# A change to a kernel

A Trainium2 kernel in raw Bass. Each change is traced through the code before it is run; then its result is given, and at the end why.

## The inputs

From the reference program:

~~~python
D_MODEL = 1024
BATCH = 1
SEQ = 512
DEPTH = 2
N_MIXERS = 3
BLOCK = 128
ROPE_THETA = 500000.0
ROPE_FRAC = 4
EPS = 1e-6
NEG_INF = -1e30
A_HEADS = 8
A_QK_DIM = 128
A_ROPE_DIM = A_QK_DIM // ROPE_FRAC
A_NOPE_DIM = A_QK_DIM - A_ROPE_DIM
A_V_DIM = 128
A_KV_RANK = 256
IDX_HEADS = 16
IDX_DIM = 64
TOPK_MAX = 256
B_HEADS = 16
B_KV_HEADS = 4
B_HEAD_DIM = 64
B_WINDOW = 128
C_HEADS = 8
C_HEAD_DIM = 128
C_BRANCHES = ((128, 1), (512, 4), (2048, 16))
MEM_LEN = 256
MEM_HEADS = 4
MEM_HEAD_DIM = 64
MEM_WIDTH = MEM_HEADS * MEM_HEAD_DIM
D_FF = 2816
CONV_WIDTH = 3
MIX_WIDTH = 1024
OUT_IN = MIX_WIDTH + MEM_WIDTH
A_SPLITS = (A_HEADS * A_QK_DIM, A_KV_RANK, A_ROPE_DIM, IDX_HEADS * IDX_DIM, IDX_DIM, IDX_HEADS, MEM_WIDTH)
B_SPLITS = (B_HEADS * B_HEAD_DIM, B_KV_HEADS * B_HEAD_DIM, B_KV_HEADS * B_HEAD_DIM, MEM_WIDTH)
C_SPLITS = (C_HEADS * C_HEAD_DIM, C_HEADS * C_HEAD_DIM, C_HEADS * C_HEAD_DIM, MEM_WIDTH)
N_A = len(range(0, DEPTH, N_MIXERS))
DEPTH_2 = 1
def setup_inputs(seed=0):
    out = dict(first_inputs(seed))
    for name, value in second_inputs(seed + 1).items():
        if name != "x":
            out[name + "_2"] = value
    return out
def setup_inputs(seed=0):
    import zlib
    import numpy as np
    out = dict(_drawn_inputs(seed))
    spreads = {}
    factors = {'g_mem': 8.0,
     'a_kv_norm': 8.0,
     'b_sinks': 22.042,
     'f_conv_b': 3.744,
     'b_mod_2': 3.682,
     'g_pre1_2': 3.705,
     'g_post1_2': 4.058,
     'g_pre2_2': 2.72,
     'g_post2_2': 4.01,
     'sink_2': 8.0,
     'conv_b_2': 25.784,
     'g_ffn': 3.285}
    for name, (base, spread) in spreads.items():
        noise = np.random.default_rng([zlib.crc32(name.encode()), seed]).standard_normal(out[name].shape)
        drawn = base * np.exp(spread * noise) if base else spread * noise
        out[name] = __import__('jax').numpy.asarray(drawn.astype(out[name].dtype))
    for name, factor in factors.items():
        out[name] = (out[name] * factor).astype(out[name].dtype)
    return out
~~~

## The kernel

This version passes the check below. Parts that the changes do not touch are left out, as marked.

~~~python
import math
from contextlib import ExitStack
import numpy as np
import concourse.bass as bass
from concourse import mybir
F32 = mybir.dt.float32
F32R = mybir.dt.float32r
I32 = mybir.dt.int32
ALU = mybir.AluOpType
ACT = mybir.ActivationFunctionType
AX = mybir.AxisListType
P = 128
S = 512
ROWT = S // P
D = 1024
DC = D // P
MEM = 256
# ... lines 18 to 26 left out
IDX_HEADS = 16
KV_RANK = 256
# ... lines 29 to 43 left out
def constants():
# ... lines 45 to 51 left out
    put("ident", np.eye(P, dtype=np.float32))
# ... lines 53 to 62 left out
    d = p % 64
    inv = np.float32(10000.0) ** (-(2.0 * (d % 16)).astype(np.float32) / np.float32(32))
    at = np.where((d < 32)[:, None], (s // 64)[None, :], (s % 64)[None, :]).astype(np.float32)
    ang = at * inv[:, None]
    sgn = np.where(d % 32 < 16, -1.0, 1.0)[:, None]
    axial = np.stack([np.cos(ang), np.sin(ang) * sgn], 1).astype(np.float32)
    i = np.arange(S)
    ang = 2 * np.pi * ((i[:, None] * i[None, :]) % S) / S
    rows = np.concatenate([np.cos(ang), -np.sin(ang)], 1) / math.sqrt(S * P)
# ... lines 72 to 78 stand in the diff
          ("b_in", 7, 2048, [2, 4, 2, 2, 2, 2, 2]), ("b_out", 8, 1280, 1),
          ("up10", HALF, 2048, 2), ("dn10", 8, HALF * P, 1), ("up11", HALF, 2048, 2), ("dn11", 8, HALF * P, 1),
          ("ctx", 1, 2048, 3),
          ("c_in", 13, 2048, [2, 2, 5] + [2] * 10),
          ("merge", 4, 2048, 4), ("c_out", 4, 2048, 2),
          ("up20", HALF, 2048, 2), ("dn20", 8, HALF * P, 1), ("up21", HALF, 2048, 2), ("dn21", 8, HALF * P, 1)]
def units(w, width):
    k, n = w.shape
    return w.reshape(k // P, P, n // width, width).transpose(2, 1, 0, 3).reshape(n // width, P, -1)
def lay_out(x):
# ... lines 89 to 92 left out
    q, ckv, kr, qi, ki, wi, qm = np.split(a, np.cumsum([1024, 256, 32, 1024, 64, 16]).tolist(), axis=1)
    misc = np.concatenate([kr, wi, np.zeros((D, 80), np.float32), ki, ki], 1)
    w["a_in"] = units(np.concatenate([ckv, misc, qi, q, qm], 1), 256)
    w["mod"] = x["w_mod_2"][0].T.reshape(24, 2, P, D).transpose(0, 2, 1, 3).reshape(24, P, 2 * D)
    uk = x["a_w_uk"][0]
    w["uk"] = units(np.concatenate([np.zeros((KV_RANK, 8, 32), np.float32), uk], 2).reshape(KV_RANK, 1024), 1024)
    w["uv"] = units(x["a_w_uv"][0].reshape(KV_RANK, 1024), 1024)
# ... lines 100 to 103 left out
    bq = b[:, :1024].reshape(D, 16, 64)[:, pair16].reshape(D, 1024)
    w["b_in"] = units(np.concatenate([b[:, 1024:1536], bq, b[:, 1536:]], 1), 256)
    bo = x["b_w_out"][0]
    w["b_out"] = units(np.concatenate([bo[:1024].reshape(16, 64, D)[pair16].reshape(1024, D), bo[1024:]]), P)
    ups = [x["f_w_up"][0], x["f_w_up"][1], x["w_up_2"][0]]
    downs = [x["f_w_down"][0], x["f_w_down"][1], x["w_down_2"][0]]
    for l in range(3):
        up = ups[l].reshape(DC, P, 2, FC, P).transpose(3, 1, 0, 2, 4).reshape(FC, P, 2048)
# ... lines 112 to 138 left out
class Phase:
# ... lines 140 to 142 left out
        self.split = split
        self.done = None
        self.free = None
    def before(self, u):
        return sum(self.tiles[:u]) if isinstance(self.tiles, list) else u * self.tiles
# ... lines 148 to 150 left out
class Chain:
    def __init__(self, eng, sem):
        self.eng, self.sem, self.n, self.off = eng, sem, 0, 0
    def step(self, ins):
        ins.then_inc(self.sem, 1)
        self.n += 1
        self.eng.wait_ge(self.sem, self.off + self.n)
# ... lines 158 to 177 left out
def program(nc, wdram, params_d, const_d, axial_d, rows_d, x_d, mem_d, ctx_d, cond_d, pos_d, out_d):
    ctx = ExitStack()
    with ctx:
        def sem(name):
            return ctx.enter_context(nc.semaphore(name))
# ... lines 183 to 185 left out
        XT = at("xT", 0, [DC, S])
        HH, HL = at("h_hi", 16, [10, S], F32R), at("h_lo", 36, [10, S], F32R)
        RAW = [at(f"raw{i}", 56 + 8 * i, [2048]) for i in range(2)]
        HI = [at(f"w_hi{i}", 72 + 8 * i, [2048], F32R) for i in range(2)]
        LO = [at(f"w_lo{i}", 88 + 8 * i, [2048], F32R) for i in range(2)]
        R = 104
        MEMT = at("memT", R, [DC, MEM])
        MEMH, MEML = at("mem_hi", R + 16, [DC, MEM], F32R), at("mem_lo", R + 24, [DC, MEM], F32R)
        AQ = at("a_q", R, [8, S])
        AQI, AK = at("a_q_idx", R + 16, [8, S]), at("a_k", R + 16, [8, S])
        CKV, KIDX, KROPE = at("c_kv", R + 32, [2, S]), at("k_idx", R + 36, [S]), at("k_rope", R + 38, [S])
        AV = at("a_v", R + 32, [ROWT, 1024])
        PICK = at("picked", R + 48, [3, S])
        CH, CL = at("c_hi", R + 56, [2, S], F32R), at("c_lo", R + 60, [2, S], F32R)
        WIDX = at("w_idx", R + 54, [ROWT, IDX_HEADS])
        QM = at("q_mem", R + 184 - 104 + 10, [2, S])
        GH, GL = at("g_hi", R, [HALF, S], F32R), at("g_lo", R + 22, [HALF, S], F32R)
        MODW, COND = [at(f"mod_w{i}", R + 44 + 8 * i, [2, D]) for i in range(2)], at("conditions", R + 60, [2, D])
# ... lines 204 to 207 left out
        GA, GF = at("gate_a", R, [8, S]), at("gate_f", R + 16, [8, S])
        CQ, FT = at("c_q", R + 32, [4, S]), at("f_t", R + 40, [4, S])
# ... lines 210 to 217 left out
        DFT = at("dft_rows", R + 64, [ROWT, 1024])
        T = at("work", R + 80, [7, S])
        TW = at("work_flat", R + 80, [7 * S])
# ... lines 221 to 233 left out
        ps = ctx.enter_context(nc.psum_tensor("psum", [P, 8 * S], F32))
        def bank(b, a=0, z=S):
            return ps[:, b * S + a:b * S + z]
        def par(name, k, n=1):
            return PRM[:, PCOL[name] + k:PCOL[name] + k + n]
        def cst(name, n=1, off=0):
            return CST[:, CCOL[name] + off:CCOL[name] + off + n]
        PH, land, split = {}, 0, 0
        for name, n, size, tiles in STREAM:
            ph = PH[name] = Phase(name, n, size, tiles, land, split)
            ph.done, ph.free = sem(f"{name}_done"), sem(f"{name}_read")
# ... lines 245 to 248 left out
        raw_landed = [sem("raw_landed0"), sem("raw_landed1")]
        hi_ready, lo_ready = sem("w_hi_ready"), sem("w_lo_ready")
        NORMS = {}
        nb = sc = 0
        for i, (name, nch, rows, splits) in enumerate([
                ("mem", 8, MEM, True), ("mix0", 8, S, True), ("ckv", 2, S, True), ("ffn0", 8, S, True),
                ("mix1", 8, S, True), ("ffn1", 8, S, True), ("final", 8, S, False), ("ctx", 8, MEM, True),
                ("pre1", 8, S, True), ("post1", 8, S, False), ("pre2", 8, S, True), ("post2", 8, S, False)]):
# ... lines 257 to 259 left out
        square_ready, square_used, root_ready = sem("square_ready"), sem("square_used"), sem("root_ready")
        scaled_ready, h_hi_ready, h_ready = sem("scaled_ready"), sem("h_hi_ready"), sem("h_ready")
        x_ready = sem("x_ready")
# ... lines 263 to 285 left out
        a_range = add_steps(
            [dict(nh=1, nk=(t + 1) * P, mask=cst("le", P) if t == 0 else PICK[:, t - 1, 0:(t + 1) * P],
                  scale=128 ** -0.5, sink=None,
# ... lines 289 to 302 left out
        def c_step(c, j, t):
            rows = slice(64 * j, 64 * j + 64)
# ... lines 305 to 307 left out
            kx = [CKX[rows, b * P:(b + 1) * P] for b in range(2)]
# ... lines 309 to 311 left out
            elif t == ROWT - 1:
# ... lines 313 to 316 left out
            return dict(nh=1, nk=n * P, mask=cst(mask, n * P), scale=0.125, sink=par("sink_c", 2 * c + j, 1),
                        qk=[(b * P, q, ks[b]) for b in range(n)], pv=[vs], out=[(64 * j, 64, t)])
        c_range = add_steps([c_step(c, j, t) for c in range(4) for j in range(2) for t in range(ROWT)],
                            2 * ROWT, [whole(c, CO) for c in range(4)])
# ... lines 321 to 323 left out
        def wide(s):
            return 640 if s >= c_range[0] else S
# ... lines 326 to 332 left out
        scores_done, max_ready, exp_done, p_ready = sem("scores_done"), sem("max_ready"), sem("exp_done"), sem("p_ready")
        turned_done, turned_ready, pv_done = sem("turned_done"), sem("turned_ready"), sem("pv_done")
        o_hi_ready, o_ready = sem("o_hi_ready"), sem("o_ready")
        def flushed(rng):
            return steps[rng[1] - 1]["flush"] + 1
        load_const, load_x, load_mem = sem("load_const"), sem("load_x"), sem("load_mem")
        load_ctx, load_tab = sem("load_ctx"), sem("load_tables")
        ones_ready, tables_ready = sem("ones_ready"), sem("tables_ready")
# ... lines 341 to 346 stand in the diff
        f1_done, f1_ready, f2_done, f2_hi, four_ready = (sem(n) for n in (
            "f1_done", "f1_ready", "f2_done", "f2_hi_ready", "four_ready"))
        gates_ready = sem("gates_ready")
        m_ready, m_hi, m_lo = sem("m_ready"), sem("m_hi_ready"), sem("m_lo_ready")
        vec_steps, act_steps = sem("vector_steps"), sem("scalar_steps")
        out_landed = sem("out_landed")
        block = ctx.enter_context(nc.Block())
        @block.sync
        def _(sp):
# ... lines 356 to 359 left out
            for ph in order:
                def load(i, j, ph=ph):
                    slot = (ph.land + j) % 2
                    if isinstance(i, int) and i == 0:
                        occupant_read(ph.land + j)
                    else:
                        sp.wait_ge(lo_ready, 2 * i + (j - 1 + ph.split))
                    u = 2 * i + j
                    src = wdram[ph.name][u] if isinstance(u, int) else \
                        wdram[ph.name][bass.ds(u, 1), :, :].rearrange("a p n -> p (a n)")
                    sp.dma_start(RAW[slot][:, 0:ph.size], src).then_inc(raw_landed[slot], 16)
                each_unit(sp, ph.n, load)
            for c in range(DC):
                sp.wait_ge(x_ready, XR["post2"] + c + 1)
                sp.dma_start(out_d[:, c, :], XT[:, c, :]).then_inc(out_landed, 16)
            sp.wait_ge(out_landed, 16 * DC)
        @block.gpsimd
        def _(pool):
            pool.memset(ONES[:], 1.0).then_inc(ones_ready, 1)
            for ph in order:
                def low(i, j, ph=ph):
                    slot = (ph.split + j) % 2
                    pool.wait_ge(hi_ready, 2 * i + (j + ph.split + 1))
                    nc.gpsimd.tensor_tensor(LO[slot][:, 0:ph.size], RAW[slot][:, 0:ph.size],
                                            HI[slot][:, 0:ph.size].bitcast(F32), ALU.subtract).then_inc(lo_ready, 1)
                each_unit(pool, ph.n, low)
        @block.scalar
        def _(act):
            chain = Chain(act, act_steps)
            def hi_unit(ph, i, j):
                slot = (ph.split + j) % 2
                act.wait_ge(raw_landed[slot], i * 16 + 16 * ((ph.land + j) // 2 + 1))
                if not isinstance(i, int) or i > 0:
                    act.wait_ge(ph.done, ph.before(2 * i + j - 1))
                elif ph.split + j >= 2:
                    g = ph.split + j - 2
                    q = max((q for q in order if q.split <= g), key=lambda q: q.split)
                    act.wait_ge(q.done, q.before(g - q.split + 1))
                nc.scalar.activation(HI[slot][:, 0:ph.size], RAW[slot][:, 0:ph.size], ACT.Copy).then_inc(hi_ready, 1)
            def next_hi(ph, i, j):
                if isinstance(i, int) and 2 * i + j == ph.n - 1:
                    k = order.index(ph) + 1
                    if ph.name != "a_in" and k < len(order):
                        hi_unit(order[k], 0, 0)
                elif j == 0:
                    hi_unit(ph, i, 1)
                else:
# ... lines 407 to 420 stand in the diff
                nc.scalar.activation(T[:, 2, 0:rows], bank(4, 0, rows), ACT.Sqrt, bias=cst("eps"),
                                     scale=1.0 / width).then_inc(root_ready, 1)
                if free is not None:
# ... lines 424 to 431 stand in the diff
            def attend(rng, between=None):
                lo, hi = rng
                def exps(s):
                    st, W = steps[s], steps[s]["nk"]
                    act.wait_ge(max_ready, s + 1)
                    if st["mask"] is None and s >= 3:
                        act.wait_ge(turned_done, s - 2)
                    for n in range(st["nh"]):
                        sm = TW[:, probs_at(s) + n * W:probs_at(s) + (n + 1) * W]
                        src = sm if st["mask"] is not None else ps[:, scores_at(s, n):scores_at(s, n) + W]
                        last = nc.scalar.activation(sm, src, ACT.Exp, bias=ST[:, s % 2, 2 + n:3 + n], scale=st["scale"],
# ... lines 443 to 447 left out
                def turned(s):
                    W = steps[s]["nk"] * steps[s]["nh"]
                    act.wait_ge(turned_done, s + 1)
# ... lines 451 to 453 left out
                    ins = nc.scalar.activation(TW[:, d:d + min(W, S)], bank(6, 0, min(W, S)), ACT.Copy)
                    if W > S:
                        a0 = scores_at(s, 1) + S - P
                        ins = nc.scalar.activation(TW[:, d + S:d + W], ps[:, a0:a0 + P], ACT.Copy)
                    ins.then_inc(turned_ready, 1)
                def flush(s):
# ... lines 460 to 462 left out
                    src = bank(7) if len(out.shape) == 2 else bank(7).rearrange("p (h n) -> p h n", h=4)
                    nc.scalar.activation(out, src, ACT.Copy).then_inc(o_hi_ready, 1)
# ... lines 465 to 476 left out
            def ffn_up(ph, first):
                def body(i, j):
                    next_hi(ph, i, j)
                    act.wait_ge(conv_ready, 2 * i + (j + 1 + first))
                    nc.scalar.activation(T[:, 2 + j, :], T[:, j, :], ACT.Silu).then_inc(silu_ready, 1)
                each_unit(act, ph.n, body)
            act.dma_start(MEMT[:], mem_d).then_inc(load_mem, 16)
            act.dma_start(CST[:], const_d).then_inc(load_const, 16)
# ... lines 485 to 521 stand in the diff
                W = (t + 1) * P
                for h in range(IDX_HEADS):
                    act.wait_ge(idx_done, n + 1)
                    if n >= 2:
                        act.wait_ge(idx_summed, n - 1)
                    nc.scalar.activation(T[:, n % 2, 0:W], bank(4 + n % 3, 0, W), ACT.Relu).then_inc(relu_ready, 1)
                    for tile in range(finished(FILL_IDX, n - 1) if n else 0, finished(FILL_IDX, n)):
                        if tile % 2:
                            hi_split(ph.split + 8 + tile // 2)
                    n += 1
            for c in range(2):
                act.wait_ge(ph.done, ph.before(10) + c + 1)
                nc.scalar.activation(QM[:, c, :], bank(c), ACT.Copy).then_inc(qkv_ready, 1)
            hi_split(ph.split + 12)
            uk, uv = PH["uk"], PH["uv"]
            for h in range(8):
                act.wait_ge(uk.done, h + 1)
                nc.scalar.activation(AK[:, h, :], bank(h % 4), ACT.Copy).then_inc(uk.free, 1)
                act.wait_ge(uk.free, h + 1)
                nc.scalar.activation(AK[0:32, h, :], KROPE[0:32, :], ACT.Copy).then_inc(qkv_ready, 1)
            act.wait_ge(qkv_ready, 11)
            for n in range(8):
                act.wait_ge(uv.done, n + 1)
                nc.scalar.activation(AV[:, n // 2, (n % 2) * S:(n % 2 + 1) * S], bank(n % 4), ACT.Copy).then_inc(uv.free, 1)
# ... lines 546 to 575 left out
            for u in range(3):
                next_hi(ph, u // 2, u % 2)
                if u == 1:
                    for t in range(ROWT):
                        act.wait_ge(ph.done, ph.before(1) + t + 1)
                        nc.scalar.activation(BV[:, t, :], bank(4 + t, 0, 256), ACT.Copy).then_inc(qkv_ready, 1)
            hi_split(ph.split + 4)
            def b_between(k):
                for tile in range(min(finished(FILL_B, k - 1) if k else 0, 8), min(finished(FILL_B, k), 8)):
                    if tile >= 6:
                        act.wait_ge(ph.done, ph.before(6) + tile - 5)
                        nc.scalar.activation(QM[:, tile - 6, :], bank(tile - 6), ACT.Copy).then_inc(qkv_ready, 1)
                    if tile % 2 and tile < 6:
                        hi_split(ph.split + 5 + tile // 2)
            attend(b_all, b_between)
            stream_only(PH["b_out"])
            norm("ffn1", lambda k: XT[:, k, :], lambda k: [(PH["b_out"].free, k + 1)], free=[(PH["b_out"].done, 8)])
            ffn(1, 22)
            act.wait_ge(o_ready, flushed(bm_range))
            act.dma_start(AXC[:], axial_d[:, 0, :]).then_inc(load_tab, 16)
            act.dma_start(AXS[:], axial_d[:, 1, :]).then_inc(load_tab, 16)
            act.wait_ge(PH["dn11"].done, 8)
            act.dma_start(CTXT[:], ctx_d).then_inc(load_ctx, 16)
            norm("final", lambda k: XT[:, k, :], lambda k: [(PH["dn11"].free, k + 1)])
            norm("ctx", lambda k: CTXT[:, k, :], lambda k: [(load_ctx, 16), (x_ready, 8)], free=[])
            ph = PH["ctx"]
            next_hi(ph, 0, 0)
            act.wait_ge(ph.done, 1)
            nc.scalar.activation(CKX[:], bank(0, 0, MEM), ACT.Copy).then_inc(ph.free, 1)
            for t in range(2):
                act.wait_ge(ph.done, t + 2)
                nc.scalar.activation(CVX[:, t, :], bank(1 + t, 0, P), ACT.Copy).then_inc(ph.free, 1)
            norm("pre1", lambda k: XT[:, k, :], lambda k: [(x_ready, XR["final"] + k + 1)], free=[(ph.done, 3)])
            ph = PH["c_in"]
            for u in range(3):
                next_hi(ph, u // 2, u % 2)
                if u == 2:
                    for t in range(ROWT):
                        act.wait_ge(ph.done, ph.before(2) + t + 2)
# ... lines 615 to 620 stand in the diff
                    if tile < 4:
                        dst = FT[:, tile, :]
                    else:
                        dst = (GA if tile < 12 else GF)[:, (tile - 4) % 8, :]
                    nc.scalar.activation(dst, bank(tile % 2), ACT.Copy).then_inc(ph.free, 1)
                    if tile % 2 and tile // 2 < 9:
# ... lines 627 to 637 stand in the diff
                    if g >= 2:
                        act.wait_ge(f2_done, g - 1)
                    nc.scalar.activation(F1[g % 2][:, 2 * t2:2 * t2 + 2, :],
# ... lines 641 to 646 stand in the diff
                for c in range(2):
                    m = 2 * u + c
                    act.wait_ge(m_ready, m + 1)
                    nc.scalar.activation(MH[:, m, :], T[:, 4 + m % 2, :], ACT.Copy).then_inc(m_hi, 1)
            stream_only(PH["c_out"])
            norm("post1", lambda k: Y[:, k, :], lambda k: [(PH["c_out"].free, k + 1)])
            norm("pre2", lambda k: XT[:, k, :], lambda k: [(x_ready, XR["post1"] + k + 1)], free=[(PH["c_out"].done, 8)])
            ffn(2, 44)
            norm("post2", lambda k: Y2[:, k, :], lambda k: [(PH["dn21"].free, k + 1)])
        @block.vector
        def _(v):
            chain = Chain(v, vec_steps)
            step = chain.step
            def norm(name, src, gain, shift=None, dst=(HH, HL), into=None):
                i, nch, rows, b, s = NORMS[name]
                v.wait_ge(root_ready, i + 1)
                step(nc.vector.reciprocal(T[:, 3, 0:rows], T[:, 2, 0:rows]))
                def low(k):
                    v.wait_ge(h_hi_ready, s + k + 1)
                    nc.vector.tensor_tensor(dst[1][:, k, 0:rows], T[:, 4 + k % 2, 0:rows],
                                            dst[0][:, k, 0:rows].bitcast(F32), ALU.subtract).then_inc(h_ready, 1)
                for k in range(nch):
                    if into is not None:
                        out = src(k) if into == "self" else T[:, 4 + k % 2, 0:rows]
                        ins = nc.vector.scalar_tensor_tensor(out=out, in0=src(k), scalar=gain(k), in1=T[:, 3, 0:rows],
                                                             op0=ALU.mult, op1=ALU.mult)
                        if into == "self":
                            ins.then_inc(x_ready, 1)
                        else:
                            step(ins)
                            nc.vector.tensor_tensor(XT[:, k, :], XT[:, k, :], out, ALU.add).then_inc(x_ready, 1)
                        continue
                    t = T[:, 4 + k % 2, 0:rows]
                    if k >= 2:
                        v.wait_ge(h_ready, s + k - 1)
                    ins = nc.vector.scalar_tensor_tensor(out=t, in0=src(k), scalar=gain(k), in1=T[:, 3, 0:rows],
                                                         op0=ALU.mult, op1=ALU.mult)
                    if shift is not None:
                        step(ins)
                        ins = nc.vector.tensor_scalar(t, t, shift(k), None, ALU.add)
                    ins.then_inc(scaled_ready, 1)
                    if k >= 1:
                        low(k - 1)
                if into is None:
                    low(nch - 1)
            ropes = []
            def rope(src, dst, cos, sin, half, done, count, n=P, swapped=None):
# ... lines 694 to 703 left out
                nc.vector.tensor_tensor(dst, dst, sw, ALU.add).then_inc(done, 1)
            def attend(rng, between=None):
                lo, hi = rng
                def maxes(s):
# ... lines 708 to 711 left out
                    if s >= 3:
                        v.wait_ge(turned_done, s - 2)
                    o = ST[:, s % 2, :]
                    for n in range(st["nh"]):
                        src = ps[:, scores_at(s, n):scores_at(s, n) + W]
                        if st["mask"] is None:
                            ins = nc.vector.tensor_reduce(o[:, n:n + 1], src, AX.X, ALU.max)
                        else:
                            ins = nc.vector.tensor_tensor_reduce(
# ... lines 721 to 724 left out
                    if st["sink"] is None:
                        nc.vector.tensor_scalar(o[:, 2:2 + nh], o[:, 0:nh], -st["scale"], None, ALU.mult).then_inc(max_ready, 1)
                    else:
                        step(nc.vector.scalar_tensor_tensor(out=o[:, 8:8 + nh], in0=o[:, 0:nh], scalar=st["scale"],
                                                            in1=st["sink"], op0=ALU.mult, op1=ALU.max))
                        nc.vector.tensor_scalar(o[:, 2:2 + nh], o[:, 8:8 + nh], -1.0, None, ALU.mult).then_inc(max_ready, 1)
                def probs(s):
# ... lines 732 to 737 left out
                    for n in range(nh):
                        sm = TW[:, probs_at(s) + n * W:probs_at(s) + (n + 1) * W]
                        ins = nc.vector.tensor_scalar(sm, sm, o[:, 10 + n:11 + n], None, ALU.mult)
                    ins.then_inc(p_ready, 1)
                def flush(s):
# ... lines 743 to 745 left out
                    src = bank(7) if len(out.shape) == 2 else bank(7).rearrange("p (h n) -> p h n", h=4)
                    nc.vector.tensor_tensor(out, src, hi_part.bitcast(F32), ALU.subtract).then_inc(o_ready, 1)
# ... lines 748 to 759 left out
            def mod_unit(u):
# ... lines 761 to 763 left out
                for c in range(2):
                    for w in range(2 if u < 8 else 1):
                        ins = nc.vector.tensor_tensor_reduce(TW[:, 4 * S:4 * S + D], MODW[u % 2][:, c, :], COND[:, w, :],
                                                             1.0, 0.0, ALU.mult, ALU.add, MODV[:, 2 * u + c, w:w + 1])
                        if c == 1 and (w == 1 or u >= 8):
                            ins.then_inc(mod_used, 1)
# ... lines 770 to 787 left out
            def ffn_up(ph, l, h, first, before):
# ... lines 789 to 792 left out
                def body(i, j):
# ... lines 794 to 805 left out
                    for k, sft in rest:
                        o, s_ = (slice(sft, S), slice(0, S - sft)) if sft > 0 else (slice(0, S + sft), slice(-sft, S))
                        ins = nc.vector.scalar_tensor_tensor(out=t[:, o], in0=a[:, s_], scalar=w(k), in1=t[:, o],
                                                             op0=ALU.mult, op1=ALU.add)
                        if k == rest[-1][0]:
                            ins.then_inc(conv_ready, 1)
# ... lines 812 to 816 left out
                    nc.vector.tensor_tensor(g, b, T[:, 2 + j, :], ALU.mult).then_inc(ph.free, 1)
# ... lines 818 to 821 left out
            def ffn(l, dst, modes):
                for h in range(2):
                    before = [(PH[f"dn{l}0"].done, 8)] if h else []
                    ffn_up(PH[f"up{l}{h}"], l, h, (2 * l + h) * HALF, before)
                    residual(PH[f"dn{l}{h}"], dst, modes[h])
            norm("mem", lambda k: MEMT[:, k, :], lambda k: par("g_mem", k), dst=(MEMH, MEML))
            norm("mix0", lambda k: XT[:, k, :], lambda k: par("g_mix", k))
# ... lines 829 to 834 left out
            v.wait_ge(h_ready, 16)
            step(nc.vector.tensor_copy(T[:, 0, :], POS[:]))
            for n, (name, quarter) in enumerate((("32", True), ("32", False), ("16", True), ("16", False))):
                ang, turns, red = T[:, 1, :], T[:, 2, :], T[:, 3 + n, :]
                step(nc.vector.tensor_scalar(ang, T[:, 0, :], cst("inv" + name), None, ALU.mult))
# ... lines 840 to 842 left out
                for k, c in enumerate((C1, C2, C3)):
                    step(nc.vector.scalar_tensor_tensor(out=red if k else red, in0=turns, scalar=-c, in1=red if k else ang,
                                                        op0=ALU.mult, op1=ALU.add))
                if quarter:
                    step(nc.vector.tensor_scalar(red, red, math.pi / 2, None, ALU.add))
                nc.vector.tensor_scalar(red, red, PI, -PI, ALU.min, ALU.max).then_inc(angle_ready, 1)
            v.wait_ge(tables_ready, 4)
            for k, (tab, name) in enumerate(((S32, "32"), (S16, "16"))):
                nc.vector.tensor_scalar(tab[:], tab[:], cst("sgn" + name), None, ALU.mult).then_inc(tables_ready, 1)
            v.wait_ge(tables_ready, 6)
            ph = PH["a_in"]
            v.wait_ge(ph.free, 2)
            v.wait_ge(ph.done, ph.before(1) + 1)
            rope(bank(2)[0:32, :], KROPE[0:32, :], C32, S32, 16, ph.free, 3, 32)
# ... lines 857 to 870 stand in the diff
                step(nc.vector.tensor_copy(acc[:, t * P:(t + 1) * P], cst("le", P)))
            def pick_eight(t, last):
                acc = PICK[:, t - 1, 0:(t + 1) * P]
                step(nc.vector.max(M8[:], acc))
                step(nc.vector.match_replace(acc, M8[:], acc, PICKED))
                if last:
                    step(nc.vector.tensor_scalar(acc, acc, PICKED / 2, NEG, ALU.is_gt, ALU.mult))
            def q_rope(tile):
                u, c = 6 + tile // 2, tile % 2
                v.wait_ge(ph.done, ph.before(u) + c + 1)
                rope(bank((u % 2) * 2 + c), AQ[:, tile, :], C32, S32, 16, ph.free, 2 * u + c + 1)
            v.wait_ge(qkv_ready, 1)
            n = 0
            for t in range(1, ROWT):
                W = (t + 1) * P
                acc = PICK[:, t - 1, 0:W]
                for h in range(IDX_HEADS):
                    v.wait_ge(relu_ready, n + 1)
                    nc.vector.scalar_tensor_tensor(out=acc, in0=T[:, n % 2, 0:W], scalar=WIDX[:, t, h:h + 1], in1=acc,
# ... lines 890 to 896 left out
            for h in range(TOPK // 8):
                pick_eight(ROWT - 1, h == TOPK // 8 - 1)
            attend(a_all)
            def derive():
              step(nc.vector.tensor_tensor(MODV[:, :, 0], MODV[:, :, 0], par("b_mod", 0, 48), ALU.add))
              step(nc.vector.tensor_tensor(MODV[:, 0:16, 1], MODV[:, 0:16, 1], par("b_mod", 0, 16), ALU.add))
              for n, (g, col, w, one) in enumerate((("g_pre1", 8, 0, 1), ("g_pre1", 8, 1, 1), ("g_post1", 16, 0, 0),
# ... lines 904 to 911 left out
            def b_tile(u, c, dst, count):
                v.wait_ge(ph.done, ph.before(u) + c + 1)
# ... lines 914 to 930 left out
            v.wait_ge(load_tab, 32)
            for u in range(2):
                q_unit(u, CQ, 2 * u, AXC, AXS, 16)
            v.wait_ge(ph.done, ph.before(2) + 1)
# ... lines 935 to 941 left out
            for u in range(4):
                for c in range(2):
                    m = 2 * u + c
                    v.wait_ge(gates_ready, 2)
# ... lines 946 to 950 left out
                    nc.vector.tensor_tensor(t, T[:, c, :], T[:, 2 + c, :], ALU.add).then_inc(m_ready, 1)
# ... lines 952 to 963 left out
        def _(pe):
# ... lines 965 to 968 left out
            def products(out, pairs, done=None):
                n = len(pairs)
                for k, (wh, wl, ah, al, swap, ready) in enumerate(pairs):
                    if ready is not None:
                        pe.wait_ge(*ready)
                    for m, (w, a) in enumerate(((wh, ah), (wh, al), (wl, ah))):
                        l, r = (a, w) if swap else (w, a)
                        ins = nc.tensor.matmul(out, l, r, start=(k == 0 and m == 0), stop=(k == n - 1 and m == 2))
                        if k == n - 1 and m == 2 and done is not None:
                            ins.then_inc(done, 1)
                        yield
            def advance(work, count=None):
                while count is None or count > 0:
                    if next(work, True):
                        return
                    count = count and count - 1
            def side_by_side(tiles, kc, act_of, ready, done):
                for _, _, b in tiles:
                    bank_free(b)
                for k in range(kc):
                    pe.wait_ge(*ready(k))
                    ah, al = act_of(k)
                    for out, weights, _ in tiles:
                        wh, wl = weights(k)
                        for m, (w, a) in enumerate(((wh, ah), (wh, al), (wl, ah))):
                            ins = nc.tensor.matmul(out, w, a, start=(k == 0 and m == 0), stop=(k == kc - 1 and m == 2))
                            if k == kc - 1 and m == 2:
                                ins.then_inc(done, 1)
                            yield
            def gemm(ph, kc, width, act_hi, act_lo, rows=S, ready=None, first8=None):
                t = ph.tiles
                period = 2 * t
                def body(i, j):
                    u = 2 * i + j
                    slot = (ph.split + j) % 2
                    pe.wait_ge(lo_ready, 2 * i + (j + ph.split + 1))
# ... lines 1005 to 1029 left out
            def t_tiles(ph, u, cs, bs, width=256, rows=S, ah=HH, al=HL, kc=DC, ready=None):
                slot = (ph.split + u) % 2
# ... lines 1032 to 1043 left out
            def r_tiles(ph, u, rts, bs, lo, n, width=256, kc=DC, ah=HH, al=HL):
                slot = (ph.split + u) % 2
# ... lines 1046 to 1051 left out
            def unit_ready(ph, u):
                pe.wait_ge(lo_ready, ph.split + u + 1)
            def norm(name):
                i, nch, rows, b, s = NORMS[name]
                bank_free(4)
                for k in range(nch):
                    pe.wait_ge(square_ready, b + k + 1)
                    nc.tensor.matmul(bank(4, 0, rows), ONES[:], T[:, k % 2, 0:rows], start=(k == 0),
                                     stop=(k == nch - 1)).then_inc(square_used, 1)
                last_read[4] = (root_ready, i + 1)
# ... lines 1062 to 1064 left out
            def attend(rng, between=None):
                lo, hi = rng
                def scores(s):
# ... lines 1068 to 1075 left out
                    for off, q, k in st["qk"]:
                        n = k.shape[-1]
                        ins = nc.tensor.matmul(ps[:, scores_at(s, 0) + off:scores_at(s, 0) + off + n], q, k,
                                               start=True, stop=True)
                    ins.then_inc(scores_done, 1)
                def turn(s):
# ... lines 1082 to 1087 left out
                    for n in range(st["nk"] * st["nh"] // P):
                        a0 = 6 * S + n * P if n < 4 else scores_at(s, 1) + S - P
                        ins = nc.tensor.transpose(ps[:, a0:a0 + P], TW[:, probs_at(s) + n * P:probs_at(s) + (n + 1) * P],
                                                  cst("ident", P))
                    ins.then_inc(turned_done, 1)
                def values(s):
# ... lines 1094 to 1102 left out
                    for n in range(st["nh"]):
                        p0, m, col = st["out"][n]
                        for b in range(kb_n):
                            c0 = turned_at(s) + (n * kb_n + b) * P
                            ins = nc.tensor.matmul(ps[p0:p0 + m, 7 * S + col * P:7 * S + (col + 1) * P],
                                                   st["pv"][n][b], TW[:, c0:c0 + P], start=(b == 0), stop=(b == kb_n - 1))
                    ins.then_inc(pv_done, 1)
# ... lines 1110 to 1127 left out
            norm("mem")
            norm("mix0")
            ph = PH["memkv"]
            for u in range(4):
# ... lines 1132 to 1135 left out
                if u % 2 == 0:
                    advance(t_tiles(ph, u, (0, 1), (b, b + 1), rows=MEM, ah=MEMH, al=MEML,
                                    ready=h_chunk("mem") if u == 0 else None))
                else:
                    advance(r_tiles(ph, u, (0, 1), (b, b + 1), 0, 256, ah=MEMH, al=MEML))
            for b in range(4):
                last_read[b] = (ph.free, 5 + b)
            ph = PH["a_in"]
            for u in range(6):
                unit_ready(ph, u)
                b = (u % 2) * 2
# ... lines 1147 to 1162 stand in the diff
                    b = (u % 2) * 2
                    yield from t_tiles(ph, u, (0, 1), (b, b + 1))
                    last_read[b], last_read[b + 1] = (ph.free, 2 * u + 1), (ph.free, 2 * u + 2)
            rest = a_rest()
            n = 0
            pe.wait_ge(ph.free, 12)
            for t in range(1, ROWT):
                for h in range(IDX_HEADS):
                    b = 4 + n % 3
# ... lines 1172 to 1178 left out
                    advance(rest, FILL_IDX)
                    n += 1
            advance(rest)
            for b in (4, 5, 6):
                last_read[b] = (relu_ready, n)
            last_read[0], last_read[1] = (qkv_ready, 2), (qkv_ready, 3)
            ph = PH["uk"]
            unit_ready(ph, 0)
            pe.wait_ge(h_ready, NORMS["ckv"][4] + 2)
            for h in range(8):
                if h >= 4:
                    last_read[h % 4] = (ph.free, h - 3)
                advance(t_tiles(ph, 0, (h,), (h % 4,), width=1024, ah=CH, al=CL, kc=2))
# ... lines 1192 to 1230 left out
            def b_between(k, first):
                if first:
# ... lines 1233 to 1235 left out
                    elif k % 4 == 2 and group == 8:
                        pe.wait_ge(qkv_ready, 17)
                else:
                    advance(rest, FILL_B)
            pe.wait_ge(qkv_ready, 15)
# ... lines 1241 to 1275 left out
            pe.wait_ge(qkv_ready, 21)
# ... lines 1277 to 1279 left out
            pe.wait_ge(load_tab, 48)
            for g in range(4):
                for t2 in range(2):
# ... lines 1283 to 1287 left out
                    for t in range(2):
                        rt = 2 * t2 + t
                        ins = nc.tensor.matmul(bank(t2, t * 256, t * 256 + 256), FT[:, g, rt * P:(rt + 1) * P],
                                               cst("dft_c", 256), start=True, stop=True)
                    ins.then_inc(f1_done, 1)
# ... lines 1293 to 1295 left out
                for n in range(8):
                    rt, part = n // 2, n % 2
                    ins = nc.tensor.matmul(bank(2 + g % 2), F1[g % 2][:, rt, part * P:(part + 1) * P],
                                           DFT[:, rt, part * S:(part + 1) * S], start=(n == 0), stop=(n == 7))
                ins.then_inc(f2_done, 1)
            last_read.update({0: (f1_ready, 7), 1: (f1_ready, 8), 2: (four_ready, 3), 3: (four_ready, 4)})
            ph = PH["merge"]
            pe.wait_ge(o_ready, flushed(c_range))
            pe.wait_ge(four_ready, 4)
            for u in range(4):
                unit_ready(ph, u)
                slot = (ph.split + u) % 2
# ... lines 1308 to 1323 left out
def kernel(**inputs):
# ... lines 1325 to 1329 left out
    const, axial, rows = constants()
# ... lines 1331 to 1344 left out
~~~

## The check

Each version is built for the chip and then run in the instruction-level simulator with its race detector on. The run must end, and the outputs must be finite and agree with the reference within bounds. A version can fail by a data race, a semaphore race, a deadlock, NaN or inf, wrong values, a read of memory that it has not written, or a refusal by the build. The simulator fills memory that was never written with NaN and refuses most reads of bytes that still belong to an earlier tile. The race detector takes semaphore waits and drains, with what follows from them, as order. Queue order serves between TensorE's matmuls and transposes, except in the row-tile case below; on another engine it does not order a compute instruction's write after an earlier compute instruction's read, whatever the distance. It also counts as data races, when nothing orders them, two engines on one PSUM bank and 32-partition quadrant, reads included; two matmuls from different row tiles of one tiling mode into one bank and quadrant; and two Pool instructions in which different Q7 cores both read or both write the same 16 partitions, the cores being counted from each operand's start partition. A wait on an engine's compute instruction covers its earlier compute instructions. Most reads of SBUF or PSUM bytes last written under another tensor's name are refused, padding included.

## Change 1, to the kernel above

~~~diff
--- before.py
+++ after.py
@@ -72,7 +72,7 @@
     rows = rows.astype(np.float32).reshape(ROWT, P, 2 * S).transpose(1, 0, 2)
     return c, axial, np.ascontiguousarray(rows)
 STREAM = [("memkv", 4, 2048, [2, 2, 2, 2]),
-          ("a_in", 11, 2048, [2, 3, 2, 2, 2, 2, 2, 2, 2, 2, 2]),
+          ("a_in", 11, 2048, 2),
           ("uk", 1, 2048, 8), ("uv", 1, 2048, 8),
           ("a_out", 8, 1280, 1),
           ("up00", HALF, 2048, 2), ("dn00", 8, HALF * P, 1), ("up01", HALF, 2048, 2), ("dn01", 8, HALF * P, 1),
@@ -341,6 +341,7 @@
         angle_ready = sem("angle_ready")
         load_cond, cond_ready = sem("load_cond"), sem("cond_ready")
         mod_landed, mod_used = [sem("mod_landed0"), sem("mod_landed1")], sem("mod_used")
+        misc_ready, misc_turned = sem("misc_ready"), sem("misc_turned")
         idx_done, relu_ready, idx_summed = sem("idx_done"), sem("relu_ready"), sem("idx_summed")
         conv_ready, silu_ready, g_ready = sem("conv_ready"), sem("silu_ready"), sem("g_ready")
         qkv_ready = sem("qkv_ready")
@@ -407,14 +408,12 @@
                     hi_unit(ph, i + 1, 0)
             def stream_only(ph):
                 each_unit(act, ph.n, lambda i, j: next_hi(ph, i, j))
-            def norm(name, src, ready, free=None, dst=(HH, HL), width=D, root_free=()):
+            def norm(name, src, ready, free=None, dst=(HH, HL), width=D, root_free=(), halfway=None, parts="squares root"):
                 i, nch, rows, b, s = NORMS[name]
-                for k in range(nch):
-                    for w in ready(k):
-                        act.wait_ge(*w)
-                    if k >= 2:
-                        act.wait_ge(square_used, b + k - 1)
-                    nc.scalar.activation(T[:, k % 2, 0:rows], src(k), ACT.Square).then_inc(square_ready, 1)
+                if "squares" in parts:
+                    squares(nch, rows, b, src, ready)
+                if "root" not in parts:
+                    return
                 for w in root_free:
                     act.wait_ge(*w)
                 act.wait_ge(square_used, b + nch)
@@ -424,8 +423,17 @@
                     for w in free:
                         act.wait_ge(*w)
                     for k in range(nch):
+                        if halfway and k == 4:
+                            halfway()
                         act.wait_ge(scaled_ready, s + k + 1)
                         nc.scalar.activation(dst[0][:, k, 0:rows], T[:, 4 + k % 2, 0:rows], ACT.Copy).then_inc(h_hi_ready, 1)
+            def squares(nch, rows, b, src, ready):
+                for k in range(nch):
+                    for w in ready(k):
+                        act.wait_ge(*w)
+                    if k >= 2:
+                        act.wait_ge(square_used, b + k - 1)
+                    nc.scalar.activation(T[:, k % 2, 0:rows], src(k), ACT.Square).then_inc(square_ready, 1)
             def hi_split(g):
                 q = max((q for q in order if q.split <= g), key=lambda q: q.split)
                 hi_unit(q, (g - q.split) // 2, (g - q.split) % 2)
@@ -485,37 +493,46 @@
             act.dma_start(PRM[:], params_d).then_inc(load_const, 16)
             act.dma_start(POS[:], pos_d.partition_broadcast(P)).then_inc(load_const, 16)
             act.dma_start(XT[:], x_d).then_inc(load_x, 16)
-            norm("mem", lambda k: MEMT[:, k, :], lambda k: [(load_mem, 16), (load_const, 48)], free=[], dst=(MEMH, MEML))
+            norm("mem", lambda k: MEMT[:, k, :], lambda k: [(load_mem, 16)], free=[], dst=(MEMH, MEML),
+                 root_free=[(load_const, 48)])
             ph = PH["memkv"]
             hi_unit(ph, 0, 0)
             hi_unit(ph, 0, 1)
-            norm("mix0", lambda k: XT[:, k, :], lambda k: [(load_x, 16)], free=[])
-            for u in range(4):
+            def mem_copies(u):
                 l, v = u // 2, u % 2
-                if u:
-                    hi_split(u + 1)
                 for c in range(2):
                     act.wait_ge(ph.done, 2 * u + c + 1)
                     b = (u % 2) * 2 + c
                     dst = MV[l][:, c, :] if v else MK[l][:, c, :]
                     nc.scalar.activation(dst, bank(b, 0, 256), ACT.Copy).then_inc(ph.free, 1)
+            def first_mem_unit():
+                mem_copies(0)
+                hi_split(2)
+            norm("mix0", lambda k: XT[:, k, :], lambda k: [(load_x, 16)], free=[], halfway=first_mem_unit)
+            for u in range(1, 4):
+                hi_split(u + 2)
+                mem_copies(u)
             for n, dst in enumerate((C32, S32, C16, S16)):
                 act.wait_ge(angle_ready, n + 1)
                 nc.scalar.activation(dst[:], T[:, 3 + n, :], ACT.Sin).then_inc(tables_ready, 1)
             ph = PH["a_in"]
-            for u in range(6):
-                next_hi(ph, u // 2, u % 2)
-                if u == 0:
-                    for c in range(2):
-                        act.wait_ge(ph.done, c + 1)
-                        nc.scalar.activation(CKV[:, c, :], bank(c), ACT.Copy).then_inc(ph.free, 1)
-                if u == 1:
-                    act.wait_ge(ph.done, ph.before(1) + 3)
-                    nc.scalar.activation(WIDX[:], bank(5, 0, 64).rearrange("p (t h) -> p t h", h=16), ACT.Copy,
-                                         scale=1.0 / 32).then_inc(qkv_ready, 1)
-                if u == 2:
-                    norm("ckv", lambda k: CKV[:, k, :], lambda k: [(ph.free, 2), (tables_ready, 6)], free=[], dst=(CH, CL),
-                         width=KV_RANK, root_free=[(ph.free, 8)])
+            for c in range(2):
+                act.wait_ge(ph.done, c + 1)
+                nc.scalar.activation(CKV[:, c, :], bank(c), ACT.Copy).then_inc(ph.free, 1)
+            act.wait_ge(tables_ready, 6)
+            ckv_norm = dict(src=lambda k: CKV[:, k, :], ready=lambda k: [(ph.free, 2)], free=[], dst=(CH, CL),
+                            width=KV_RANK, root_free=[(ph.free, 4)])
+            norm("ckv", parts="squares", **ckv_norm)
+            hi_split(ph.split + 2)
+            act.wait_ge(ph.done, 3)
+            nc.scalar.activation(PICK[:, 0, :], bank(2), ACT.Copy).then_inc(misc_ready, 1)
+            hi_split(ph.split + 3)
+            norm("ckv", parts="root", **ckv_norm)
+            act.wait_ge(misc_turned, 1)
+            nc.scalar.activation(WIDX[:], bank(5).rearrange("p (t h) -> p t h", h=P)[:, :, 32:48], ACT.Copy,
+                                 scale=1.0 / 32).then_inc(qkv_ready, 1)
+            for u in range(4, 7):
+                hi_split(ph.split + u)
             hi_split(ph.split + 7)
             n = 0
             for t in range(1, ROWT):
@@ -615,6 +632,7 @@
                         nc.scalar.activation(CV[:, t, :], bank(4 + t, 0, P), ACT.Copy).then_inc(qkv_ready, 1)
             hi_split(ph.split + 4)
             act.wait_ge(ph.free, 5)
+            act.dma_start(DFT[:], rows_d).then_inc(load_tab, 16)
             def c_between(k):
                 for tile in range(finished(FILL_C, k - 1) if k else 0, finished(FILL_C, k)):
                     act.wait_ge(ph.done, ph.before(3) + tile + 1)
@@ -627,11 +645,7 @@
                         hi_split(ph.split + 5 + tile // 2)
             attend(c_range, c_between)
             c_between(32)
-            act.wait_ge(turned_done, c_range[1])
-            act.dma_start(DFT[:], rows_d).then_inc(load_tab, 16)
             act.wait_ge(ph.free, ph.total - 4)
-            for n, gate in enumerate((GA, GF)):
-                nc.scalar.activation(gate[:], gate[:], ACT.Sigmoid).then_inc(gates_ready, 1)
             for g in range(4):
                 for t2 in range(2):
                     act.wait_ge(f1_done, 2 * g + t2 + 1)
@@ -641,6 +655,9 @@
                                          bank(t2).rearrange("p (t n) -> p t n", t=2), ACT.Copy).then_inc(f1_ready, 1)
                 act.wait_ge(f2_done, g + 1)
                 nc.scalar.activation(HH[:, 4 + g, :], bank(2 + g % 2), ACT.Copy).then_inc(f2_hi, 1)
+                if g in (1, 2):
+                    gate = (GA, GF)[g - 1]
+                    nc.scalar.activation(gate[:], gate[:], ACT.Sigmoid).then_inc(gates_ready, 1)
             ph = PH["merge"]
             for u in range(4):
                 next_hi(ph, u // 2, u % 2)
@@ -857,14 +874,15 @@
             v.wait_ge(ph.done, ph.before(1) + 2)
             rope(bank(3), KIDX[:], C16, S16, 8, ph.free, 4)
             v.wait_ge(ph.free, 4)
+            norm("ckv", lambda k: CKV[:, k, :], lambda k: par("kv_norm", k), dst=(CH, CL))
+            v.wait_ge(h_ready, NORMS["ckv"][4] + 2)
             def q_unit(u, dst, n, cos, sin, half):
                 for c in range(2):
                     v.wait_ge(ph.done, ph.before(u) + c + 1)
                     rope(bank((u % 2) * 2 + c), dst[:, n + c, :], cos, sin, half, ph.free, 2 * u + c + 1)
             for u in range(2, 6):
                 q_unit(u, AQI, 2 * (u - 2), C16, S16, 8)
-                if u == 3:
-                    norm("ckv", lambda k: CKV[:, k, :], lambda k: par("kv_norm", k), dst=(CH, CL))
+            v.wait_ge(qkv_ready, 1)
             for t in range(1, ROWT):
                 acc = PICK[:, t - 1, :]
                 step(nc.vector.memset(acc[:, 0:t * P], 0.0))
@@ -1147,16 +1165,14 @@
                 advance(t_tiles(ph, u, (0, 1), (b, b + 1), ready=h_chunk("mix0") if u == 0 else None))
                 last_read[b], last_read[b + 1] = (ph.free, 2 * u + 1), (ph.free, 2 * u + 2)
                 if u == 1:
-                    slot = (ph.split + u) % 2
+                    norm("ckv")
+                    pe.wait_ge(misc_ready, 1)
                     bank_free(5)
                     for rt in range(ROWT):
-                        advance(products(bank(5, rt * 16, rt * 16 + 16), [
-                            (HI[slot][:, k * 256 + 32:k * 256 + 48], LO[slot][:, k * 256 + 32:k * 256 + 48],
-                             HH[:, k, rt * P:(rt + 1) * P], HL[:, k, rt * P:(rt + 1) * P], True, None)
-                            for k in range(DC)], ph.done if rt == ROWT - 1 else None))
+                        ins = nc.tensor.transpose(bank(5, rt * P, (rt + 1) * P), PICK[:, 0, rt * P:(rt + 1) * P],
+                                                  cst("ident", P))
+                    ins.then_inc(misc_turned, 1)
                     last_read[5] = (qkv_ready, 1)
-                if u == 3:
-                    norm("ckv")
             def a_rest():
                 for u in range(6, 11):
                     unit_ready(ph, u)
~~~

### Trace

1. Hunks in order.
- STREAM: `a_in` tiles become 2 throughout, so `before(u)` = 2u and total 22. The wi products no longer count in `a_in_done`.
- New semaphores `misc_ready` and `misc_turned`.
- Scalar `norm` is split into `squares` and root, with a `halfway` hook at k = 4.
- Start of scalar: the `load_const` wait moves from the mem squares to `root_free`. Memkv unit 0 copies (banks 0, 1) go inside mix0. The splits of memkv 2, 3 and a_in 0, 1 come one step earlier.
- Scalar a_in: CKV copies, ckv squares, copy of bank 2 to `PICK[:, 0, :]`, root, then WIDX from bank 5.
- The DFT load moves before the C attention, and its `turned_done` wait goes.
- The two gate sigmoids move into the g loop, after g = 1 and g = 2.
- Vector: the ckv norm follows the unit 1 ropes; new waits on `h_ready` and on `qkv_ready` 1 before the PICK memset.
- PE: ckv norm after unit 1, then four transposes of PICK into bank 5.

2. Does the mem norm still read constants safely? Its squares read only MEMT, covered by `load_mem` 16. The sqrt reads `cst("eps")` after `root_free` waits for `load_const` 48, the full count of three DMAs. Vector reads `g_mem` after `root_ready`, which follows that wait. The new root placement covers both readers.

3. Can `halfway` deadlock? Scalar stops at k = 4 for memkv `done` 1 and 2. PE has already had all 8 mix0 squares, and unit 0 needs `h_chunk("mem")` and `lo_ready` 1. Pool supplies the latter from `hi_unit(ph, 0, 0)`, issued before mix0. Vector's later mix0 chunks are not needed by unit 0. `hi_split(2)` waits `done` 2, already met. No cycle forms.

4. Splits by hand. u = 1: `hi_split(3)` needs memkv done 4 (unit 1, banks 2 and 3). u = 2: `hi_split(4)` is a_in unit 0 and needs done `before(3)` = 6. Unit 2 uses banks 0, 1, freed by `mem_copies(0)`. u = 3: `hi_split(5)` needs done 8; unit 3 uses banks 2, 3, freed by `mem_copies(1)`. Then a_in units 2 and 3 are split singly, 4 to 6 in the loop, 7 after it. Each unit is split once, in order, so the `hi_ready` counts hold. The name `ph` is still memkv when each copy runs.

5. The ckv squares write T 0 and 1. Vector used those rows for angles; `act.wait_ge(tables_ready, 6)` stands before the squares. PE's norm needs `square_ready` for two chunks, which scalar issues before it needs anything from unit 1. The root waits for `ph.free` 4, given by vector after both ropes, and vector then waits for the root. That chain advances.

6. Bank 2 in a_in unit 1. PE writes bank 2 as tile 2, raising `done` to 3. The new scalar lines are `act.wait_ge(ph.done, 3)` and `activation(PICK[:, 0, :], bank(2), ACT.Copy)`, a read of all 128 partitions. Vector has, unchanged, `v.wait_ge(ph.free, 2)`, `v.wait_ge(ph.done, ph.before(1) + 1)` = 3, and `rope(bank(2)[0:32, :], KROPE[0:32, :], ..., ph.free, 3, 32)`. That reads partitions 0 to 31 of bank 2. Is either read ordered behind the other?

7. Scalar before vector: vector would need a wait on something scalar signals after the copy. `ph.free` 2 comes from the CKV copies, which precede it. `misc_ready` is waited on only by PE in the printed lines. The rope body is partly left out, but it is an unchanged helper, and the new semaphore did not exist for it. Its printed arguments give it only `ph.free` and a count.

8. Vector before scalar: between the CKV copies and the bank 2 copy, scalar waits on `tables_ready` 6 (before the rope), `raw_landed`, `ph.done` 2 and `ph.done` 3. The `ph.free` 4 wait is in the root part, after the copy and after `hi_split(ph.split + 3)`. Neither direction is ordered. Both engines are released by the same increment of `done` to 3, so overlap is likely as well as permitted. The Trainium skill's PSUM page states that ScalarE and VectorE reading one bank and 32-partition quadrant at once collide, reads against reads included. The check counts this as a data race. Before the change scalar read only bank 5 in this unit, so the pairing is new.

9. Are the values of the misc path right? Tile 2 holds kr in rows 0 to 31, wi in 32 to 47, zeros above. Each transpose puts tokens on partitions and those rows on columns `rt*128 + 0..127`. The view `(t h)` with h = 128, slice 32:48, is [128, 4, 16], matching WIDX. Bank 5 holds 512 fp32, exactly one bank. The input PICK and the ident are fp32 in SBUF and the output is fp32. PE reads ident after `misc_ready`, which follows scalar's `load_const` wait.

10. PICK reuse: PE transposes, `misc_turned`, the WIDX copy, `qkv_ready` 1, and vector's `v.wait_ge(qkv_ready, 1)` before `memset(acc...)` form a chain. PE's later write to bank 2 in unit 3 also comes after its own wait on `misc_ready`, so it cannot overtake the scalar copy.

11. DFT load: `load_tab` reaches 48 only with the third DMA. Could it help fill vector's wait for 32? Scalar issues it after `ph.free` 5 of c_in, and vector frees those tiles after its `load_tab` 32 wait, so that wait is past. DFT spans R+64 to R+80 and the work area starts at R+80. The other tensors in that range are in left-out lines, so that overlap stays undecided.

12. Gates: scalar waits `ph.free` total − 4 before the g loop. Sigmoids raise `gates_ready` to 1 and 2, and vector waits for 2 before using either gate. All four g rounds depend on PE and `f2_done`, not on merge, so no cycle appears.

13. Weighing: the schedule advances, and the new layout and values agree with the consumers. The unordered scalar and vector reads of bank 2, quadrant 0, are met early, in a_in unit 1. The early DFT load is only an open question and comes much later. The forecast is a reported PSUM bank conflict between the PICK copy and the KROPE rope.

Verdict before the run: it fails with a data race (chance of passing: 7 in 100).

### Result

The version failed with a data race.

~~~text
PsumBankConflict: PSUM bank conflict (core 0): Activation READ(psum) and the earlier DVE READ(psum) both use PSUM bank 2, partitions 0-31, and nothing orders them: the earlier instruction is DVE instruction #72 and engine Activation is only synchronized with DVE instructions through #71.
Prior Instruction I-3648 : DVE StreamShuffle wait:S[a_in_done]>=3 out=[dt.float32@work_106_set+1024:[[3584, 32], [1, 512]]] in=[dt.float32@psum_set+1024:[[4096, 32], [1, 512]]] mask=(16, 17, 18, 19, 20, 21, 22, 23, 24, 25, 26, 27, 28, 29, 30, 31, 0, 1, 2, 3, 4, 5, 6, 7, 8, 9, 10, 11, 12, 13, 14, 15)  update:S[vector_steps]++1
Current Instruction I-1298 : ACT Activation wait:S[a_in_done]>=3 out=[dt.float32@picked_68_set:[[1536, 128], [1, 512]]] in=[dt.float32@psum_set+1024:[[4096, 128], [1, 512]], 0, 1, 0] func=ActivationFunctionType.Copy  update:S[misc_ready]++1
~~~

## Trying a fix

Steps 6 to 8 found this fault: DVE instruction #72 is the `StreamShuffle` of `rope(bank(2)[0:32, :], ...)`, I-1298 the copy into `PICK`, and both wait only for `a_in_done` 3. Scalar must also wait for `ph.free` 3, raised by that rope's last instruction.

~~~diff
--- before.py
+++ after.py
@@ -526,4 +526,5 @@
             hi_split(ph.split + 2)
             act.wait_ge(ph.done, 3)
+            act.wait_ge(ph.free, 3)
             nc.scalar.activation(PICK[:, 0, :], bank(2), ACT.Copy).then_inc(misc_ready, 1)
             hi_split(ph.split + 3)
~~~

The two CKV copies bring `ph.free` to 2 and the KROPE rope to 3, so all its bank 2 reads precede the copy. That rope needs unit 1 and tables already made, nothing that scalar issues later, so no cycle forms. PE's next write to bank 2 still follows `misc_ready`. The main risk is the early DFT load: left-out tensors may share its bytes during the C attention, a fault that this stop would have hidden. Chance of passing: 77 in 100.

The patched version passed the check.

The pass confirms that no reported race stands between the two bank 2 readers and that the wait is met; the patched version was not run on a chip. It cures the fault and keeps the change. It gives up overlap of the `PICK` copy, and of the unit 3 split behind it, with the KROPE rope. The feared DFT overlap brought no fault in the check, which is no separate proof of that hunk.

## Why change 1 failed

The deciding rule is in the check's text and on the Trainium skill's PSUM page: two engines may not use one bank and quadrant at once, even if both only read. Before the change, vector was the only reader of that bank in this unit; scalar took only `bank(5, 0, 64)`. On a chip, by the same page, such reads raise `PSUM_COLLISION` (status 1004) and mostly return wrong data.

The trace in hindsight. Steps 6 to 8 decided the case and hold: they found the two readers behind one `done` value and tested both directions for an order. Step 8's list of scalar waits leaves out `(ph.free, 2)` in the squares; scalar's own CKV copies meet that one, so it orders nothing against the rope. Step 7 rested partly on the left-out part of the rope body. Step 11 is false where it puts all the other tensors of the DFT range in left-out lines: the printed `COND`, 8 KiB at R+60, reaches R+68 and so shares R+64 to R+68 with `DFT`. Its question about tensors in the left-out lines stays open. The moved splits, the bank 5 view and the gate order also stand in the patched version.

To carry over. When a change adds an access to a PSUM bank on one engine, list every other engine that reads or writes the same bank and quadrant, and look for waits or drains that order the two accesses, because shared reads collide as well. Two readers released by the same producer increment are not ordered by it.
